# A change to a kernel

A Trainium2 kernel in raw Bass. Each change is traced through the code before it is run; then its result is given, and at the end why.

## The inputs

From the reference program:

~~~python
D_MODEL = 2048
BATCH = 1
SEQ = 256
DEPTH = 1
ATTN_WIDTH = D_MODEL // 2
HEAD_DIM = 64
N_Q_HEADS = ATTN_WIDTH // HEAD_DIM
N_KV_HEADS = 2
GROUP = N_Q_HEADS // N_KV_HEADS
KV_WIDTH = N_KV_HEADS * HEAD_DIM
WINDOW = 128
BLOCK = 128
RNN_WIDTH = D_MODEL - ATTN_WIDTH
RNN_HEAD_DIM = 128
N_RNN_HEADS = RNN_WIDTH // RNN_HEAD_DIM
CHUNK = 64
MIX_WIDTH = ATTN_WIDTH + RNN_WIDTH
D_FF = 4 * D_MODEL
IN_WIDTH = ATTN_WIDTH + 2 * KV_WIDTH + 4 * RNN_WIDTH
SPLITS = tuple(int(s) for s in np.cumsum([ATTN_WIDTH, KV_WIDTH, KV_WIDTH,
                                           RNN_WIDTH, RNN_WIDTH, RNN_WIDTH]))
EPS = 1e-6
DEPTH_2 = 2
MIX = D_MODEL
D_MLA = MIX // 2
D_CONV = MIX - D_MLA
N_HEADS = 8
NOPE_DIM = 128
ROPE_DIM = 64
V_DIM = D_MLA // N_HEADS
QK_DIM = NOPE_DIM + ROPE_DIM
Q_LORA = 512
KV_LORA = 256
ROPE_THETA = 10000.0
Q_BLOCK = 128
CONV_K = 31
IN_COLS = Q_LORA + KV_LORA + ROPE_DIM + D_MLA + 2 * D_CONV + D_CONV
_drawn_inputs = setup_inputs
def setup_inputs(seed=0):
    out = dict(first_inputs(seed))
    for name, value in second_inputs(seed + 1).items():
        if name != "x":
            out[name + "_2"] = value
    return out
def setup_inputs(seed=0):
    import zlib
    import numpy as np
    out = dict(_drawn_inputs(seed))
    spreads = {}
    factors = {'rnn_lb_logits': 8.0,
     'ada_b_2': 4.919,
     'norm_g_2': 3.803,
     'q_lat_g_2': 8.0,
     'kv_lat_g_2': 8.0,
     'q_norm_g_2': 8.0,
     'k_norm_g_2': 8.0,
     'glu_b_2': 8.0,
     'dw_b_2': 8.0,
     'conv_ln_g_2': 5.493,
     'conv_ln_b_2': 8.0,
     'b_pw_2': 8.0}
    for name, (base, spread) in spreads.items():
        noise = np.random.default_rng([zlib.crc32(name.encode()), seed]).standard_normal(out[name].shape)
        drawn = base * np.exp(spread * noise) if base else spread * noise
        out[name] = __import__('jax').numpy.asarray(drawn.astype(out[name].dtype))
    for name, factor in factors.items():
        out[name] = (out[name] * factor).astype(out[name].dtype)
    return out
~~~

## The kernel

This version passes the check below. Parts that the changes do not touch are left out, as marked.

~~~python
from contextlib import ExitStack
import numpy as np
import concourse.bass as bass
from concourse import mybir
F32 = mybir.dt.float32
F32R = mybir.dt.float32r
U32 = mybir.dt.uint32
I32 = mybir.dt.int32
ACT = mybir.ActivationFunctionType
ALU = mybir.AluOpType
AX = mybir.AxisListType
EPS = 1e-6
NRAW = 4
TAPS = (4, 3)
ADA_OUT = 8
NHL = 4
# ... lines 17 to 20 left out
    at, out = 0, {}
# ... lines 22 to 64 left out
        tt = np.array([b * 2 * m + m + i for b in range(64 // m) for i in range(m)])[None, :]
# ... lines 66 to 69 left out
    at, out = 0, {}
# ... lines 71 to 87 left out
    def __init__(self, e, signals):
        self.e, self.signals, self.passed = e, signals, {}
    def wait_ge(self, name, value):
        if self.passed.get(name, 0) < value:
            self.passed[name] = value
            self.e.wait_ge(self.signals[name], value)
class Course:
    def __init__(self, chunks, split, adaptive):
        self.chunks, self.split, self.adaptive = chunks, split, adaptive
        self.halves = [(i, k0, min(2, nk - k0), w, k0 + 2 >= nk) for i, (kind, _, nk, w, *_) in enumerate(chunks)
                       if kind == "w" for k0 in range(0, nk, 2)]
        self.strands, self.half, self.cut, self.opened = [], 0, 0, 0
        self.turn, self.held = 0, None
    def small_bank(self):
        self.turn += 1
        if 4 + self.turn % 4 == self.held:
            self.turn += 1
        return 4 + self.turn % 4
    def start(self, strand):
        self.strands.append(strand)
        return strand
    def beat(self, n=1):
        for strand in list(self.strands):
            for _ in range(n):
# ... lines 112 to 119 stand in the diff
            elif self.cut < self.half + NHL:
# ... lines 121 to 126 stand in the diff
        for j in range(n.first, n.first + n.count):
            _, _, nk, w, _ = self.halves[j]
            assert j == self.half and w == n.width and j < self.cut
# ... lines 130 to 136 stand in the diff
    def tap_steps(self, L, c0):
        yield range(4)
# ... lines 139 to 142 left out
            n, turn = n + k, turn + 1
    def drain(self, *strands):
# ... lines 145 to 153 stand in the diff
        for n in ("w_in2", "w_q_up", "w_kv_up", "w_pw", "w_out2"):
            sizes[f"{n}_{layer}"] = sizes[n]
    chunks, order = [], []
    adaptive = [(layer, third, k) for layer in range(2) for third in range(3) for k in range(16)]
    turn = 0
    def weights(tensor, which, k0=0, k1=None, pair=None):
        nonlocal turn
        kts, widths = sizes[tensor]
        for g in which:
            w = widths[g]
            order.append((tensor, g, k0, k1 or kts, kts, w, turn % 2 if pair is None else pair))
            turn += pair is None
            for k in range(k0, k1 or kts, 4):
                nk = min(4, kts - k)
                a = kts * 128 * sum(widths[:g]) + k * 128 * w
                chunks.append(("w", t[tensor][a:a + 128 * nk * w].rearrange("(p w) -> p w", p=128), nk, w))
    def spread(n, *parts):
        n0 = len(chunks)
        for tensor, which in parts:
            weights(tensor, which)
        fresh = chunks[n0:]
        del chunks[n0:]
        for q, c in enumerate(fresh):
            chunks.append(c)
            for _ in range((q + 1) * n // len(fresh) - q * n // len(fresh)):
                layer, third, k = adaptive.pop(0)
                at = 128 * (48 * layer + 16 * third + k)
# ... lines 181 to 189 stand in the diff
        weights(f"w_in2_{layer}", (5, 4))
        weights(f"w_q_up_{layer}", range(3))
        weights(f"w_in2_{layer}", (6, 7, 8, 9))
# ... lines 193 to 200 left out
    group, first, stored, taken, before = {}, 0, 0, 0, {}
    for tensor, g, k0, k1, kts, w, pair in order:
# ... lines 203 to 218 stand in the diff
    return chunks, group
# ... lines 220 to 226 stand in the diff
    "rope_v rope_t up_relu up_sq up_h up_l "
# ... lines 228 to 234 stand in the diff
    m = {}
    def sb(c, name, shape, dt=F32):
        m[name] = c.enter_context(nc.sbuf_tensor(name, shape, dt))
    sb(ctx, "X", [128, 2, 2048])
    sb(ctx, "HTh", [128, 16, 256], F32R)
    sb(ctx, "HTl", [128, 16, 256], F32R)
# ... lines 241 to 247 left out
    sb(ctx, "CN", [128, nconst])
    sb(ctx, "Y", [128, 2, 2048])
# ... lines 250 to 254 left out
    sb(ctx, "ST", [128, 64])
    sb(ctx, "MODC", [128, 2, 3, 16])
    for i in range(8):
        m[f"PS{i}"] = ctx.enter_context(nc.psum_tensor(f"PS{i}", [128, 512], F32))
    sb(ctx, "VT", [128, 4, 256])
# ... lines 260 to 281 left out
    with ExitStack() as c:
        sb(c, "GB1", [128, 2048])
        sb(c, "SJ", [128, 512])
# ... lines 285 to 290 stand in the diff
        sb(c, "KV", [128, 3, 256])
        with ExitStack() as d:
# ... lines 293 to 298 left out
                sb(f, "GT", [128, 2048])
                sb(f, "OH", [128, 8, 256], F32R)
                sb(f, "OL", [128, 8, 256], F32R)
# ... lines 302 to 316 left out
def views(m):
    col, place = columns()[0], constant_places()[0]
    def pk(name):
        a, n = col[name]
        return m["PK"][:, a:a + n]
    def cn(name):
        a, n = place[name]
        return m["CN"][:, a:a + n]
    return pk, cn
def bc_tok(v, n):
# ... lines 327 to 335 stand in the diff
    pe = Queue(e, signals)
    pk, cn = views(m)
    ident, ones = cn("ident"), cn("ones")
    bank = [m[f"PS{i}"] for i in range(8)]
    free = {}
    HTh, HTl, Y, VT = m["HTh"], m["HTl"], m["Y"], m["VT"]
# ... lines 342 to 345 left out
    course = Course(chunks, split, adaptive)
    def small():
        b = course.small_bank()
        if b in free:
            pe.wait_ge(*free[b])
# ... lines 351 to 356 stand in the diff
        if n.pair >= 2 and n.k0 == 0:
            for b in (2 * n.pair, 2 * n.pair + 1):
                pe.wait_ge(*free[b])
        bk = [bank[2 * n.pair], bank[2 * n.pair + 1]]
        kt = n.k0
        for j, nk in course.begin(n):
            wh, wl, w = m[f"WH{j % NHL}"], m[f"WL{j % NHL}"], n.width
            pe.wait_ge("split", j + 1)
            for kk in range(nk):
                pe.wait_ge(*ready(kt))
                first, final = kt == 0, kt == n.kts - 1
                ah, al = act_h(kt), act_l(kt)
                for i in range(cols or 0):
                    sh = wh[:, kk * w + 128 * i:kk * w + 128 * i + 128]
                    sl = wl[:, kk * w + 128 * i:kk * w + 128 * i + 128]
                    out = bk[i // 2][:, 256 * (i % 2):256 * (i % 2) + 256]
# ... lines 373 to 389 stand in the diff
            free[2 * n.pair] = free[2 * n.pair + 1] = n.taken
    def tile_of(name, first=0):
        return lambda kt: m[name][:, first + kt, :]
    hidden = tile_of("HTh"), tile_of("HTl")
    def turn(q):
# ... lines 395 to 407 stand in the diff
    def attention():
        QA, KA, VA, S, PT = m["QA"], m["KA"], m["VA"], m["S"], m["PT"]
# ... lines 410 to 448 left out
        free[b] = ("att_ms", 1)
# ... lines 450 to 487 left out
    def head_outputs():
        HS, SR = m["HS"], m["S"][:, :, 0:256]
# ... lines 490 to 525 left out
    def rope_tables():
        yield
        yield
# ... lines 529 to 551 left out
    def heads(L):
        QP, KV, HS, SQR = m["QP"], m["KV"], m["HS"], m["SQR"]
# ... lines 554 to 631 left out
        while any(strand in course.strands for strand in taps):
# ... lines 633 to 639 left out
        free[b] = ("n_mean", L + 1)
# ... lines 641 to 648 left out
        free[b] = ("n_ms", 2 * L + 1)
# ... lines 650 to 683 left out
    side_h = course.start(head_outputs())
    for g in range(2):
# ... lines 686 to 705 stand in the diff
            products(group[f"w_in2_{L}", g], *hidden, h, cols=4)
        taps = [course.start(convolution(L, 0))]
# ... lines 708 to 728 left out
        mla = tile_of("OH"), tile_of("OL"), lambda kt: ("o_l", 4 * L + kt // 2 + 1)
        for cg in range(2):
            products(group[f"w_out2_{L}", cg, "half"], *mla, rows=(0, 512))
        course.drain(side, norm)
# ... lines 733 to 743 stand in the diff
    pk, cn = views(m)
    ident = cn("ident")
    mask_words = cn("masks").bitcast(U32)
    bank = [m[f"PS{i}"] for i in range(8)]
    X, Y, ST, HTh, HTl, VT = m["X"], m["Y"], m["ST"], m["HTh"], m["HTl"], m["VT"]
    MODC, HS, MXB = m["MODC"], m["HS"], m["MXB"]
    col = columns()[0]
    def tt(name, out, a, b, op):
        return e.tensor_tensor(out, a, b, op).then_inc(signals[name], 1)
# ... lines 753 to 756 left out
    def adaptive(i):
# ... lines 758 to 762 left out
        e.scalar_tensor_tensor(raw[:, :], raw[:, :], 1.0, m["CB"][:, :], ALU.mult, ALU.mult,
                               accum_out=mod[:, k:k + 1]).then_inc(signals["ada"], 1)
        if k == 15:
            a = col[f"ada_b{layer}"][0] + 16 * third
            dve.wait_ge("pk", 16)
            dve.wait_ge("ada", n)
            tt("ada_col", mod, mod, m["PK"][:, a:a + 16], ALU.add)
# ... lines 770 to 797 stand in the diff
            if q < 2:
                dve.wait_ge("ht_h", 16 * q + kt + 1)
                e.scalar_tensor_tensor(HTl[:, kt, :], b[:, 0:256], gain[:, kt:kt + 1], HTh[:, kt, :].bitcast(F32),
                                       ALU.mult, ALU.subtract).then_inc(signals["ht_l"], 1)
            else:
                dve.wait_ge("ht_v", 16 * (q - 2) + kt + 1)
# ... lines 804 to 809 stand in the diff
        RB, OA = MXB, m["QA"]
# ... lines 811 to 983 left out
    def head_outputs():
        HS = m["HS"]
# ... lines 986 to 1019 left out
    def rope_tables():
        COS, SIN, KQ = m["COS"], m["SIN"], MXB
# ... lines 1022 to 1117 left out
    def heads(L):
        KV, HS, SQR, COS, SIN = m["KV"], m["HS"], m["SQR"], m["COS"], m["SIN"]
# ... lines 1120 to 1216 left out
    def channel_norm(L, taps):
        UG, MU, RV = m["UG"], m["R2"], MXB
        while any(strand in course.strands for strand in taps):
# ... lines 1220 to 1223 left out
        e.tensor_scalar(MU[:, :], b[:, 0:256], 1.0 / 1024, None, ALU.mult).then_inc(signals["n_mean"], 1)
# ... lines 1225 to 1232 left out
        e.tensor_scalar(RV[:, :], b[:, 0:256], 1.0 / 1024.0, EPS, ALU.mult, ALU.add).then_inc(signals["n_ms"], 1)
# ... lines 1234 to 1238 left out
        for f in range(0, 8, 2):
            dve.wait_ge("p_h", 8 * L + f // 2 + 1)
            tt("p_l", HTl[:, 8 + f:10 + f, :], UG[:, f:f + 2, :], HTh[:, 8 + f:10 + f, :].bitcast(F32), ALU.subtract)
            yield
    def gate_rows(L):
# ... lines 1244 to 1271 stand in the diff
    course.group(group["w_in", 0])
    side_a = course.start(attention())
# ... lines 1274 to 1290 left out
    for q, (first, src) in enumerate(((0, m["QA"]), (8, m["FR"]))):
        for i in (0, 4):
# ... lines 1293 to 1331 stand in the diff
            course.group(n)
            dve.wait_ge("half_done", n.done)
            dve.wait_ge("uz", L + 1)
            dve.wait_ge(*group[f"w_in2_{L}", g + 1].taken)
# ... lines 1336 to 1364 left out
        for cg in range(2):
# ... lines 1366 to 1368 left out
        for g in range(2):
# ... lines 1370 to 1378 left out
            op.then_inc(signals["taken"], 1)
            for i in range(4 * g, 4 * g + 4, 2):
                dve.wait_ge("p_h", 8 * L + 4 + i // 2 + 1)
# ... lines 1382 to 1397 stand in the diff
    pk, cn = views(m)
    bank = [m[f"PS{i}"] for i in range(8)]
    X, Y, ST, HTh, HTl, VT = m["X"], m["Y"], m["ST"], m["HTh"], m["HTl"], m["VT"]
    MODC, HS, MXB = m["MODC"], m["HS"], m["MXB"]
    def split(j, i, k0, nk, w, final):
        act.wait_ge(f"raw{i % NRAW}", 16 * (i // NRAW + 1))
        if j >= NHL:
            act.wait_ge("half_done", j - NHL + 1)
        e.activation(m[f"WH{j % NHL}"][:, 0:nk * w], m[f"RAW{i % NRAW}"][:, k0 * w:(k0 + nk) * w],
                     ACT.Copy).then_inc(signals["high"], 1)
    def adaptive(i):
        pass
    course = Course(chunks, split, adaptive)
# ... lines 1411 to 1422 stand in the diff
            gain = pk(("mix_pre", "mlp_pre")[q])
        else:
            act.wait_ge("gc", L + 1)
            act.wait_ge("ada_col", 3 * L + 2)
        for kt in range(16):
            b = small()
            act.wait_ge("turned", 16 * q + kt + 1)
            if q < 2:
                e.activation(HTh[:, kt, :], b[:, 0:256], ACT.Copy, scale=gain[:, kt:kt + 1]).then_inc(
                    signals["ht_h"], 1)
            else:
                e.activation(HTh[:, kt, :], b[:, 0:256], ACT.Identity, scale=ST[:, kt:kt + 1],
                             bias=MODC[:, L, 0, kt:kt + 1])
                if kt >= 4:
# ... lines 1437 to 1444 stand in the diff
        for g in range(2):
            while ("query", g) not in flags:
# ... lines 1447 to 1544 left out
    def head_outputs():
        HS, SR = m["HS"], m["S"][:, :, 0:256]
# ... lines 1547 to 1570 left out
    def rope_tables():
        act.wait_ge("att_out", 8)
        act.wait_ge("r_done", 2)
        e.dma_start(HS[:, :].bitcast(I32), t["positions"].broadcast_to([128, 256])).then_inc(signals["pos"], 16)
        yield
        yield
        act.wait_ge("rope_v", ROPE_STEPS)
        e.activation(m["COS"][:, :], m["COS"][:, :], ACT.Sin)
        e.activation(m["SIN"][:, :], m["SIN"][:, :], ACT.Sin).then_inc(signals["rope_t"], 2)
# ... lines 1580 to 1619 left out
    def heads(L):
        QP, KV, HS, SQR = m["QP"], m["KV"], m["HS"], m["SQR"]
# ... lines 1622 to 1687 left out
        while any(strand in course.strands for strand in taps):
# ... lines 1689 to 1723 left out
    def store_R(n, dst):
        act.wait_ge("half_done", n.done)
        for i in range(2):
            op = e.activation(dst(i), bank[2 * n.pair + i][:, :], ACT.Copy)
        op.then_inc(signals["stored"], 1)
    def store_biased(n, dst, func, bias):
        act.wait_ge("half_done", n.done)
        for f in range(4):
# ... lines 1732 to 1758 stand in the diff
    e.dma_start(m["SINK"][:, :], t["sinks"].broadcast_to([128, 16])).then_inc(signals["sink"], 16)
    QA, KA, VA, FR, QR = m["QA"], m["KA"], m["VA"], m["FR"], m["QR"]
# ... lines 1761 to 1796 left out
    for first, src, name, ready in ((0, QA, "att_out", (4, 8)), (8, FR, "r_done", (1, 2))):
        for i in (0, 4):
            act.wait_ge(name, ready[i // 4])
            e.activation(HTh[:, first + i:first + i + 4, :], src[:, i:i + 4, :], ACT.Copy).then_inc(
                signals["mix_h"], 1)
    act.wait_ge("mix_l", 4)
# ... lines 1803 to 1852 stand in the diff
            n = group[f"w_in2_{L}", g]
# ... lines 1854 to 1893 left out
        for cg in range(2):
            course.group(group[f"w_out2_{L}", cg, "half"])
        course.drain(side, norm)
        for g in range(2):
            course.group(group[f"w_pw_{L}", g])
            for i in range(4 * g, 4 * g + 4, 2):
# ... lines 1900 to 1912 stand in the diff
    nconst = constant_places()[1]
    halves, adaptive, emptied = 0, 0, []
    for kind, _, nk, *_ in chunks:
        if kind == "w":
            halves += (nk + 1) // 2
            emptied.append(("split", halves))
# ... lines 1919 to 1926 stand in the diff
        if i >= NRAW:
            sp.wait_ge(*emptied[i - NRAW])
        e.dma_start(m[f"RAW{i % NRAW}"][:, 0:nk * w], src).then_inc(signals[f"raw{i % NRAW}"], 16)
    for cg in range(4):
# ... lines 1931 to 1941 left out
        signals = {name: ctx.enter_context(nc.semaphore(name)) for name in SIGNALS}
# ... lines 1943 to 1967 left out
        cols = w[:, c:c + n] if order is None else w[:, order[c:c + n]]
# ... lines 1969 to 2003 left out
    pk = np.zeros((128, ncol), np.float32)
    def put(name, v):
        at, n = col[name]
# ... lines 2007 to 2045 left out
~~~

## The check

Each version is built for the chip and then run in the instruction-level simulator with its race detector on. The run must end, and the outputs must be finite and agree with the reference within bounds. A version can fail by a data race, a semaphore race, a deadlock, NaN or inf, wrong values, a read of memory that it has not written, or a refusal by the build. The simulator fills memory that was never written with NaN and refuses most reads of bytes that still belong to an earlier tile.

## Change 1, to the kernel above

~~~diff
--- before.py
+++ after.py
@@ -112,8 +112,8 @@
                 if next(strand, "end") == "end":
                     self.strands.remove(strand)
                     break
-    def cut_ahead(self):
-        while self.opened < len(self.chunks):
+    def cut_ahead(self, most=99):
+        while self.opened < len(self.chunks) and most:
             if self.chunks[self.opened][0] == "a":
                 self.adaptive(self.opened)
                 self.opened += 1
@@ -121,6 +121,7 @@
                 self.split(self.cut, *self.halves[self.cut])
                 self.opened += self.halves[self.cut][-1]
                 self.cut += 1
+                most -= 1
             else:
                 break
     def begin(self, n):
@@ -130,7 +131,8 @@
             yield j, nk
             self.half += 1
             self.beat()
-            self.cut_ahead()
+            if not (n.staggered and j >= n.done - 2):
+                self.cut_ahead()
     def group(self, n):
         for _ in self.begin(n):
             pass
@@ -145,9 +147,10 @@
         while any(s in self.strands for s in strands):
             self.beat()
 class Group:
-    def __init__(self, first, count, k0, kts, width, pair, taken, before):
+    def __init__(self, first, count, k0, kts, width, pair, taken, before, staggered):
         self.first, self.count, self.k0, self.kts, self.width = first, count, k0, kts, width
         self.pair, self.taken, self.before, self.done = pair, taken, before, first + count
+        self.staggered = staggered
 def weight_course(t):
     sizes = weight_groups()
     for layer in range(2):
@@ -181,9 +184,12 @@
                 chunks.append(("a", t["ada_w"][at:at + 128, :], 1, 2048, (layer, third, k)))
     weights("w_in", MIX_ORDER)
     weights("w_out", range(1))
-    spread(ADA_OUT, ("w_out", range(1, 4)))
-    spread(len(adaptive), ("w_up", range(8)), ("w_down", range(4)), ("w_up", range(8, 16)),
-           ("w_down", range(4, 8)))
+    spread(ADA_OUT, ("w_out", range(1, 3)))
+    weights("w_out", (3,))
+    weights("w_up", (0,))
+    spread(len(adaptive), ("w_up", range(1, 8)), ("w_down", range(4)), ("w_up", range(8, 16)),
+           ("w_down", range(4, 7)))
+    weights("w_down", (7,))
     for layer in range(2):
         weights(f"w_in2_{layer}", (1, 0, 3, 2))
         weights(f"w_kv_up_{layer}", range(4))
@@ -203,16 +209,22 @@
         count = (k1 - k0 + 1) // 2
         mark = None
         if k1 == kts:
-            if tensor[:4] == "w_pw" or tensor[:6] == "w_out2" or (tensor == "w_down" and g >= 4) or (
-                    tensor[:5] == "w_in2" and g in (0, 4)):
+            if tensor[:4] == "w_pw" or (tensor[:5] == "w_in2" and g in (0, 4)):
                 taken += 1
                 mark = ("taken", taken)
+            elif tensor[:6] == "w_out2":
+                mark = ("g_mul", 8 * int(tensor[7]) + 2 * g + 2)
+            elif tensor == "w_out":
+                mark = ("y_gain", 2 * g + 2)
+            elif tensor == "w_down" and g >= 4:
+                mark = ("y_sum", 2 * g - 6)
             elif tensor == "w_up":
                 mark = ("up_relu", 2 * g + 2)
             else:
                 stored += 1
                 mark = ("stored", stored)
-        n = Group(first, count, k0, kts, w, pair, mark, None if k0 else before.get(pair))
+        staggered = (tensor, g) in (("w_out", 3), ("w_down", 7)) or (tensor[:6] == "w_out2" and g == 3)
+        n = Group(first, count, k0, kts, w, pair, mark, None if k0 else before.get(pair), staggered)
         before[pair] = mark
         group[(tensor, g) if k1 == kts else (tensor, g, "half")] = n
         first += count
@@ -220,7 +232,7 @@
 SIGNALS = (
     "raw0 raw1 raw2 raw3 x0 x1 pk id cn c sink gain pos out "
     "high split half_done stored taken ada ada_col c_act "
-    "mean_sum mean root rstd xs turned ht_v ht_h ht_l x_sq x_up mix_h mix_l y_sq y_gain "
+    "warm mean_sum mean root rstd xs turned ht_v ht_h ht_l x_sq x_up x_wide x_row mix_h mix_l tile0 y_sum y_sq y_gain "
     "score score_in top top_neg soft_exp soft_sink soft_add probs pt_mm pt pv oa att_sq att_ss att_ms att_root att_out "
     "ones_row lb lb_sig r_sig r_f r_log r_key r_cum r_last r_att r_diag r_gap r_exp0 r_edge r_cross r_ax "
     "r_diff r_exp r_pair r_level r_head r_out r_sq r_ss r_ms r_root r_wide r_unit r_done "
@@ -228,7 +240,7 @@
     "gc uz taps0 taps1 l_sq l_ss l_rms l_root l_mul l_h l_l "
     "q_rope_sq h_sq h_sum h_rope_sum h_ms h_root h_gain h_rot h_sin h_rope h_wide h_apply "
     "a_score a_in a_top a_exp a_add a_probs a_tp a_pt a_pv a_out o_h o_l "
-    "n_sum n_mean n_sub n_sq n_ss n_ms n_root n_scale n_silu p_h p_l pw g_mm g_row x2"
+    "n_sum n_mean n_sub n_sq n_ss n_ms n_root n_scale n_silu p_h p_l pw g_mm g_row g_mul x2"
 ).split()
 def tiles(nc, ctx):
     ncol, nconst = columns()[1], constant_places()[1]
@@ -285,6 +297,7 @@
     with ExitStack() as c:
         sb(c, "Uh", [128, 32, 256], F32R)
         sb(c, "Ul", [128, 32, 256], F32R)
+        sb(c, "XR", [128, 256])
     with ExitStack() as c:
         sb(c, "UV", [128, 8, 286])
         sb(c, "UG", [128, 8, 256])
@@ -327,9 +340,9 @@
     return v.rearrange("p (o t) -> p o t", o=1).broadcast_to([128, n, 256])
 def flat(v):
     return v.rearrange("p a b -> p (a b)")
+X_LATE = ((), (), (1,), (2,), (3,), (4, 5), (6,), (7,))
 PARTS = (slice(0, 128), slice(128, 384))
-X_SQ = (2, 6, 10, 18)
-SQUARES = ((44, 1), (44, 2), (44, 2), (44, 4))
+TURNED_BY = ((2, 4, 6, 8), (5, 6, 7, 8), (3, 4, 6, 8), (5, 6, 7, 8))
 V4 = "p (h c t) -> p h c t"
 def tensor_program(e, m, signals, plan):
     chunks, group = plan
@@ -351,6 +364,40 @@
         return b
     def mm(b, c0, c1, lhs, rhs, st, sp, rows=slice(0, 128)):
         return e.matmul(bank[b][rows, c0:c1], lhs, rhs, start=st, stop=sp, skip_group_check=True)
+    def row_products(bk, cols, rows, tt, ah, al, wh, wl, at, first, final):
+        c, width = rows
+        sh, sl = ah[:, 128 * tt:128 * tt + 128], al[:, 128 * tt:128 * tt + 128]
+        mh, ml = wh[:, at + c:at + c + width], wl[:, at + c:at + c + width]
+        out = bk[1][:, width * tt:width * tt + width] if cols else bk[tt][:, 0:width]
+        st = first and not (cols and tt)
+        e.matmul(out, sh, mh, start=st, stop=False, skip_group_check=True)
+        e.matmul(out, sh, ml, start=False, stop=False, skip_group_check=True)
+        return e.matmul(out, sl, mh, start=False, stop=final, skip_group_check=True)
+    def staggered(n, act_h, act_l, ready):
+        if n.before:
+            pe.wait_ge(*n.before)
+        if n.pair >= 2:
+            for b in (2 * n.pair, 2 * n.pair + 1):
+                pe.wait_ge(*free[b])
+        bk = [bank[2 * n.pair], bank[2 * n.pair + 1]]
+        def tile(j, nk, tt):
+            for kk in range(nk):
+                kt = 2 * (j - n.first) + kk
+                op = row_products(bk, None, (0, n.width), tt, act_h(kt), act_l(kt), m[f"WH{j % NHL}"],
+                                  m[f"WL{j % NHL}"], kk * n.width, kt == 0, kt == n.kts - 1)
+            return op
+        for j, nk in course.begin(n):
+            pe.wait_ge("split", j + 1)
+            for kk in range(nk):
+                pe.wait_ge(*ready(2 * (j - n.first) + kk))
+            op = tile(j, nk, 0)
+            if j == n.done - 1:
+                op.then_inc(signals["tile0"], 1)
+            if j > n.first:
+                tile(j - 1, 2, 1).then_inc(signals["half_done"], 1)
+        tile(j, nk, 1).then_inc(signals["half_done"], 1)
+        if n.pair >= 2:
+            free[2 * n.pair] = free[2 * n.pair + 1] = n.taken
     def products(n, act_h, act_l, ready, cols=None, rows=None):
         if n.before:
             pe.wait_ge(*n.before)
@@ -373,17 +420,8 @@
                     e.matmul(out, sh, ah, start=first and i % 2 == 0, stop=False, skip_group_check=True)
                     e.matmul(out, sh, al, start=False, stop=False, skip_group_check=True)
                     op = e.matmul(out, sl, ah, start=False, stop=final, skip_group_check=True)
-                if rows:
-                    c, width = rows
-                    for tt in range(2):
-                        sh, sl = ah[:, 128 * tt:128 * tt + 128], al[:, 128 * tt:128 * tt + 128]
-                        mh = wh[:, kk * w + c:kk * w + c + width]
-                        ml = wl[:, kk * w + c:kk * w + c + width]
-                        out = bk[1][:, width * tt:width * tt + width] if cols else bk[tt][:, 0:width]
-                        st = first and not (cols and tt)
-                        e.matmul(out, sh, mh, start=st, stop=False, skip_group_check=True)
-                        e.matmul(out, sh, ml, start=False, stop=False, skip_group_check=True)
-                        op = e.matmul(out, sl, mh, start=False, stop=final, skip_group_check=True)
+                for tt in range(2) if rows else ():
+                    op = row_products(bk, cols, rows, tt, ah, al, wh, wl, kk * w, first, final)
                 kt += 1
             op.then_inc(signals["half_done"], 1)
         if n.pair >= 2:
@@ -395,13 +433,26 @@
         for kt in range(16):
             b = small()
             pe.wait_ge("id", 16)
-            pe.wait_ge("xs", 8 * q + 2 * (kt // 4) + 2)
+            if q == 1:
+                pe.wait_ge("x_up", TURNED_BY[q][kt // 4])
+            else:
+                pe.wait_ge("xs", 8 * (q - (q > 1)) + TURNED_BY[q][kt // 4])
             for tt in range(2):
-                op = e.transpose(bank[b][:, 128 * tt:128 * tt + 128], Y[:, tt, 128 * kt:128 * kt + 128], ident)
+                op = e.transpose(bank[b][:, 128 * tt:128 * tt + 128],
+                                 m["X" if q == 1 else "Y"][:, tt, 128 * kt:128 * kt + 128], ident)
             op.then_inc(signals["turned"], 1)
             free[b] = ("ht_l", 16 * q + kt + 1) if q < 2 else ("ht_v", 16 * (q - 2) + kt + 1)
             if kt % 2:
                 yield
+        if q == 1:
+            yield
+            b = small()
+            pe.wait_ge("rstd", 5)
+            for tt in range(2):
+                op = mm(b, 128 * tt, 128 * tt + 128, m["ST"][:, 54 + tt:55 + tt].broadcast_to([128, 128]), ident,
+                        tt == 0, tt == 1)
+            op.then_inc(signals["x_wide"], 1)
+            free[b] = ("x_row", 1)
     def h_ready(q):
         return lambda kt: ("ht_l", 16 * q + kt + 1)
     flags = set()
@@ -686,20 +737,26 @@
         products(group["w_in", 9 + g], *hidden, h, cols=4)
         flags.add(("late", g))
     course.drain(side_a, side_r, side_h)
-    for cg in range(4):
-        products(group["w_out", cg], *hidden, lambda kt: ("mix_l", kt // 4 + 1), rows=(0, 512))
+    mixed = lambda kt: ("mix_l", kt // 4 + 1)
+    for cg in range(3):
+        products(group["w_out", cg], *hidden, mixed, rows=(0, 512))
+    staggered(group["w_out", 3], *hidden, mixed)
     course.start(turn(1))
+    course.cut_ahead()
     course.beat(2)
-    course.start(rope_tables())
     h = h_ready(1)
     for half in range(2):
+        ready = lambda kt: ("up_l", 16 * half + kt // 2 + 1)
         for g in range(8):
             products(group["w_up", 8 * half + g], *hidden, h, cols=4)
-        for cg in range(4):
-            products(group["w_down", 4 * half + cg], tile_of("Uh"), tile_of("Ul"),
-                     lambda kt: ("up_l", 16 * half + kt // 2 + 1), rows=(0, 512))
+            if half == 0 and g == 0:
+                course.start(rope_tables())
+        for cg in range(3 if half else 4):
+            products(group["w_down", 4 * half + cg], tile_of("Uh"), tile_of("Ul"), ready, rows=(0, 512))
+    staggered(group["w_down", 7], tile_of("Uh"), tile_of("Ul"), ready)
     for L in range(2):
         course.start(turn(2 + L))
+        course.cut_ahead()
         course.beat(2)
         h = h_ready(2 + L)
         for g in (1, 0):
@@ -733,11 +790,12 @@
         for g in range(2):
             products(group[f"w_pw_{L}", g], tile_of("HTh", 8), tile_of("HTl", 8),
                      lambda kt: ("p_l", 8 * L + kt // 2 + 1), cols=4)
-        for cg in range(4):
-            products(group[f"w_out2_{L}", cg], lambda kt: m["OH"][:, kt, :] if kt < 8 else HTh[:, kt - 8, :],
-                     lambda kt: m["OL"][:, kt, :] if kt < 8 else HTl[:, kt - 8, :],
-                     lambda kt: ("o_l", 4 * L + kt // 2 + 1) if kt < 8 else ("p_l", 8 * L + kt // 2 + 1),
-                     rows=(0, 512))
+        both = (lambda kt: m["OH"][:, kt, :] if kt < 8 else HTh[:, kt - 8, :],
+                lambda kt: m["OL"][:, kt, :] if kt < 8 else HTl[:, kt - 8, :],
+                lambda kt: ("o_l", 4 * L + kt // 2 + 1) if kt < 8 else ("p_l", 8 * L + kt // 2 + 1))
+        for cg in range(3):
+            products(group[f"w_out2_{L}", cg], *both, rows=(0, 512))
+        staggered(group[f"w_out2_{L}", 3], *both)
 def vector_program(e, m, signals, plan):
     chunks, group = plan
     dve = Queue(e, signals)
@@ -770,28 +828,30 @@
     course = Course(chunks, split, adaptive)
     def small():
         return bank[course.small_bank()]
-    rows = [0, 0]
-    def row_rstd(slot, first, count, n, *before):
-        s = ST[:, slot:slot + 2]
+    rows = [0, 0, 0]
+    def mean_square(slot, width, first, count, n, *before):
+        s = ST[:, slot:slot + width]
         dve.wait_ge(*before)
-        src = ST[:, first:first + 2]
+        src = ST[:, first:first + width]
         if count > 1:
             rows[0] += 1
-            e.tensor_reduce(s, ST[:, first:first + 2 * count].rearrange("p (t c) -> p t c", t=2), AX.X,
+            e.tensor_reduce(s, ST[:, first:first + width * count].rearrange("p (t c) -> p t c", t=width), AX.X,
                             ALU.add).then_inc(signals["mean_sum"], 1)
             dve.wait_ge("mean_sum", rows[0])
             src = s
         rows[1] += 1
         e.tensor_scalar(s, src, 1.0 / n, EPS, ALU.mult, ALU.add).then_inc(signals["mean"], 1)
-        dve.wait_ge("root", rows[1])
+    def row_rstd(slot, width=1):
+        rows[2] += 1
+        s = ST[:, slot:slot + width]
+        dve.wait_ge("root", rows[2])
         e.reciprocal(s, s).then_inc(signals["rstd"], 1)
-        dve.wait_ge("rstd", rows[1])
+        dve.wait_ge("rstd", rows[2])
+    def scaled(t, *cs):
+        for c in cs:
+            e.tensor_scalar(Y[:, t, 512 * c:512 * c + 512], X[:, t, 512 * c:512 * c + 512], ST[:, 54 + t:55 + t], None,
+                            ALU.mult).then_inc(signals["xs"], 1)
     def turn(q):
-        row_rstd(54, *SQUARES[q], 2048.0, "x_sq", X_SQ[q])
-        for c in range(4):
-            for tt_ in range(2):
-                e.tensor_scalar(Y[:, tt_, 512 * c:512 * c + 512], X[:, tt_, 512 * c:512 * c + 512],
-                                ST[:, 54 + tt_:55 + tt_], None, ALU.mult).then_inc(signals["xs"], 1)
         gain = pk(("mix_pre", "mlp_pre")[q]) if q < 2 else None
         for kt in range(16):
             b = small()
@@ -804,6 +864,12 @@
                 tt("ht_l", HTl[:, kt, :], VT[:, kt % 4, :], HTh[:, kt, :].bitcast(F32), ALU.subtract)
             if kt % 2:
                 yield
+        if q == 1:
+            mean_square(54, 2, 44, 4, 2048.0, "x_sq", 10)
+            row_rstd(54, 2)
+            yield
+            wide.append(small())
+    wide = []
     flags = set()
     def attention():
         S, MX, SM = m["S"], m["MX"], m["SM"]
@@ -1244,28 +1310,48 @@
         for j in range(4):
             course.small_bank()
             yield
-    def rows_gained(n, cg, add, gain, at):
-        bk = [bank[2 * n.pair], bank[2 * n.pair + 1]]
+    def gates(L):
+        dve.wait_ge("ada_col", 3 * L + 2)
+        if L:
+            dve.wait_ge("ht_v", 16)
+        e.scalar_tensor_tensor(ST[:, 0:16], MODC[:, L, 1, :], 1.0, pk(f"norm_g{L}"), ALU.add, ALU.mult).then_inc(
+            signals["gc"], 1)
+    def sums(n, cg, i):
         cols = slice(512 * cg, 512 * cg + 512)
-        if add:
-            dve.wait_ge("half_done", n.done)
-            for i in range(2):
-                op = e.tensor_tensor(Y[:, i, cols], bk[i][:, :], Y[:, i, cols], ALU.add)
-            op.then_inc(signals["taken"], 1)
-        dve.wait_ge("gain", 16 * (2 + cg if add else 1))
-        for i in range(2):
-            dve.wait_ge("y_sq", 2 * at + i + 1)
-            tt("y_gain", Y[:, i, cols], Y[:, i, cols], gain, ALU.mult)
-    def finish_rows(r):
-        row_rstd(42, 32, 4, 2048.0, "y_sq", 8 * r + 8)
-        dve.wait_ge("y_gain", 8 * r + 8)
-        for tt_ in range(2):
-            for c in range(2):
-                x, y = X[:, tt_, 1024 * c:1024 * c + 1024], Y[:, tt_, 1024 * c:1024 * c + 1024]
-                e.scalar_tensor_tensor(x, y, ST[:, 42 + tt_:43 + tt_], x, ALU.mult, ALU.add).then_inc(
-                    signals["x_up"], 1)
+        tt("y_sum", Y[:, i, cols], bank[2 * n.pair + i][:, :], Y[:, i, cols], ALU.add)
+    def gained(r, n, cg, i):
+        cols = slice(512 * cg, 512 * cg + 512)
+        dve.wait_ge("gain", 16 * (2 + cg if r else 1))
+        dve.wait_ge("y_sq", 8 * r + 2 * cg + i + 1)
+        if r:
+            tt("y_gain", Y[:, i, cols], Y[:, i, cols], UR[1], ALU.mult)
+        else:
+            tt("y_gain", Y[:, i, cols], bank[2 * n.pair + i][:, :], m["GB1"][:, cols], ALU.mult)
+    def row_norm(r, n, i):
+        mean_square(42 + i, 1, 32 + 4 * i, 4, 2048.0, "y_sq", 8 * r + 6 + i + 1)
+        gained(r, n, 3, i)
+        row_rstd(42 + i)
+        dve.wait_ge("y_gain", 8 * r + 6 + i + 1)
+    def updated(i, *cs):
+        for c in cs:
+            x, y = X[:, i, 512 * c:512 * c + 512], Y[:, i, 512 * c:512 * c + 512]
+            e.scalar_tensor_tensor(x, y, ST[:, 42 + i:43 + i], x, ALU.mult, ALU.add).then_inc(signals["x_up"], 1)
+    UR = [flat(VT[:, 2 * i:2 * i + 2, :]) for i in range(2)]
+    e.memset(ST[:, 62:63], 1.0).then_inc(signals["warm"], 1)
+    dve.wait_ge("x0", 16)
+    e.scalar_tensor_tensor(Y[:, 0, :], X[:, 0, :], 1.0, X[:, 0, :], ALU.mult, ALU.mult,
+                           accum_out=ST[:, 44:45]).then_inc(signals["x_sq"], 1)
+    mean_square(54, 2, 44, 1, 2048.0, "x_sq", 2)
+    row_rstd(54, 2)
+    for c in range(2):
+        scaled(0, c)
+        scaled(1, c)
     course.start(turn(0))
+    course.cut_ahead(1)
     course.beat()
+    for c in range(2, 4):
+        scaled(0, c)
+        scaled(1, c)
     course.cut_ahead()
     course.beat()
     course.group(group["w_in", 2])
@@ -1293,39 +1379,76 @@
             at = slice(first + i, first + i + 4)
             dve.wait_ge("mix_h", 2 * q + i // 4 + 1)
             tt("mix_l", HTl[:, at, :], src[:, i:i + 4, :], HTh[:, at, :].bitcast(F32), ALU.subtract)
-    for cg in range(4):
-        course.group(group["w_out", cg])
-        rows_gained(group["w_out", cg], cg, False, m["GB1"][:, 512 * cg:512 * cg + 512], cg)
-    finish_rows(0)
+    for cg in range(3):
+        n = group["w_out", cg]
+        course.group(n)
+        for i in range(2):
+            gained(0, n, cg, i)
+    n = group["w_out", 3]
+    course.group(n)
+    for i in range(2):
+        row_norm(0, n, i)
+        updated(i, 0, 1, 2, 3)
     course.start(turn(1))
-    course.beat(2)
-    course.start(rope_tables())
-    UR = [flat(VT[:, 2 * i:2 * i + 2, :]) for i in range(2)]
+    course.beat()
+    course.cut_ahead(1)
+    course.beat()
+    course.cut_ahead()
     for half in range(2):
         for g in range(8):
-            course.group(group["w_up", 8 * half + g])
+            n = group["w_up", 8 * half + g]
+            course.group(n)
+            if half == 0 and g == 0:
+                course.start(rope_tables())
+                dve.wait_ge("x_wide", 1)
+                e.tensor_copy(m["XR"][:, :], wide[0][:, 0:256]).then_inc(signals["x_row"], 1)
+                dve.wait_ge("x_row", 1)
+            dve.wait_ge("half_done", n.done)
+            for i in range(2):
+                e.scalar_tensor_tensor(VT[:, 2 * i:2 * i + 2, :],
+                                       bank[2 * n.pair + i][:, :].rearrange("p (a b) -> p a b", a=2), 0.0,
+                                       bc_tok(m["XR"][:, :], 2), ALU.max, ALU.mult).then_inc(signals["up_relu"], 1)
             for i in range(2):
                 at = slice(4 * g + 2 * i, 4 * g + 2 * i + 2)
-                n = 16 * half + 2 * g + i + 1
-                dve.wait_ge("up_relu", n)
-                tt("up_sq", UR[i], UR[i], UR[i], ALU.mult)
-                dve.wait_ge("up_h", n)
+                dve.wait_ge("up_h", 16 * half + 2 * g + i + 1)
                 tt("up_l", flat(m["Ul"][:, at, :]), UR[i], flat(m["Uh"][:, at, :]).bitcast(F32), ALU.subtract)
         for cg in range(4):
             n = group["w_down", 4 * half + cg]
+            if half and cg == 3:
+                gates(0)
             course.group(n)
-            if half:
-                rows_gained(n, cg, True, UR[1], 4 + cg)
-    finish_rows(1)
+            for i in range(2) if half and cg < 3 else ():
+                if i == 0:
+                    dve.wait_ge("half_done", n.done)
+                    sums(n, cg, 0)
+                    sums(n, cg, 1)
+                gained(1, n, cg, i)
+    dve.wait_ge("tile0", 2)
+    sums(n, 3, 0)
+    row_norm(1, n, 0)
+    updated(0, 0)
+    dve.wait_ge("half_done", n.done)
+    sums(n, 3, 1)
+    updated(0, 1, 2, 3)
+    row_norm(1, n, 1)
+    updated(1, 0, 1)
+    mean_square(54, 1, 44, 4, 2048.0, "x_sq", 14)
+    updated(1, 2, 3)
+    row_rstd(54)
+    scaled(0, 0, 1)
+    mean_square(55, 1, 48, 4, 2048.0, "x_sq", 18)
+    row_rstd(55)
+    scaled(1, 0, 1)
+    for c in range(2, 4):
+        scaled(0, c)
+        scaled(1, c)
     for L in range(2):
-        dve.wait_ge("ada_col", 3 * L + 2)
-        if L:
-            dve.wait_ge("ht_v", 16)
-        e.scalar_tensor_tensor(ST[:, 0:16], MODC[:, L, 1, :], 1.0, pk(f"norm_g{L}"), ALU.add, ALU.mult).then_inc(
-            signals["gc"], 1)
         course.start(turn(2 + L))
-        course.beat(2)
-        dve.wait_ge("x_sq", X_SQ[2 + L])
+        course.beat()
+        course.cut_ahead(1)
+        course.beat()
+        course.cut_ahead()
+        dve.wait_ge("x_sq", 8 * L + 18)
         e.memset(m["UV"][:, :, 0:30], 0.0).then_inc(signals["uz"], 1)
         def glued(g, c0):
             n = group[f"w_in2_{L}", g]
@@ -1382,16 +1505,27 @@
                 tt("p_l", HTl[:, i:2 + i, :], CG[:, i:i + 2, :], HTh[:, i:2 + i, :].bitcast(F32), ALU.subtract)
         for cg in range(4):
             n = group[f"w_out2_{L}", cg]
+            cols = slice(512 * cg, 512 * cg + 512)
+            if cg == 3 and L == 0:
+                gates(1)
             course.group(n)
-            cols = slice(512 * cg, 512 * cg + 512)
-            dve.wait_ge("half_done", n.done)
             dve.wait_ge("g_row", 4 * L + 4)
             for i in range(2):
-                op = e.tensor_tensor(Y[:, i, cols], bank[2 * n.pair + i][:, :], m["GT"][:, cols], ALU.mult)
-            op.then_inc(signals["taken"], 1)
-            dve.wait_ge(*n.taken)
-            for i in range(2):
-                tt("x2", X[:, i, cols], X[:, i, cols], Y[:, i, cols], ALU.add)
+                if cg == 3 and i == 0:
+                    dve.wait_ge("tile0", 3 + L)
+                else:
+                    dve.wait_ge("half_done", n.done)
+                if cg < 3 and i:
+                    continue
+                for t in range(2) if cg < 3 else (i,):
+                    tt("g_mul", Y[:, t, cols], bank[2 * n.pair + t][:, :], m["GT"][:, cols], ALU.mult)
+                for t in range(2) if cg < 3 else (i,):
+                    dve.wait_ge("g_mul", 8 * L + 2 * cg + t + 1)
+                    tt("x2", X[:, t, cols], X[:, t, cols], Y[:, t, cols], ALU.add)
+                if cg == 3 and L == 0:
+                    mean_square(54 + i, 1, 44 + 4 * i, 4, 2048.0, "x_sq", 18 + 7 + i)
+                    row_rstd(54 + i)
+                    scaled(i, 0, 1, 2, 3)
 def scalar_program(e, m, signals, plan, t):
     chunks, group = plan
     act = Queue(e, signals)
@@ -1411,12 +1545,13 @@
     def small():
         return bank[course.small_bank()]
     rows = [0]
-    def row_root(slot):
+    def row_root(slot, width=1):
         rows[0] += 1
         act.wait_ge("mean", rows[0])
-        e.activation(ST[:, slot:slot + 2], ST[:, slot:slot + 2], ACT.Sqrt).then_inc(signals["root"], 1)
+        e.activation(ST[:, slot:slot + width], ST[:, slot:slot + width], ACT.Sqrt).then_inc(signals["root"], 1)
+    def root_table():
+        e.activation(ST[:, 63:64], ST[:, 62:63], ACT.Sqrt)
     def turn(q):
-        row_root(54)
         L = q - 2
         if q < 2:
             act.wait_ge("pk", 16)
@@ -1437,8 +1572,14 @@
                     act.wait_ge("ht_l", 16 * q + kt - 3)
                 e.activation(VT[:, kt % 4, :], b[:, 0:256], ACT.Identity, scale=ST[:, kt:kt + 1],
                              bias=MODC[:, L, 0, kt:kt + 1]).then_inc(signals["ht_v"], 1)
+            for at in X_LATE[kt // 2] if q == 1 and kt % 2 else ():
+                row_square(0, at // 4, at % 4)
             if kt % 2:
                 yield
+        if q == 1:
+            row_root(54, 2)
+            yield
+            course.small_bank()
     flags = set()
     def attention():
         S, MX, SM, PT, OA = m["S"], m["MX"], m["SM"], m["PT"], m["QA"]
@@ -1732,27 +1873,26 @@
             op = e.activation(dst(f), bank[2 * n.pair + f // 2][:, 256 * (f % 2):256 * (f % 2) + 256], func,
                               bias=bias[:, f:f + 1])
         op.then_inc(signals["stored"], 1)
-    def row_squares(n, cg, junk, at):
-        act.wait_ge(*n.taken)
-        for i in range(2):
-            if at or i:
-                act.wait_ge("y_sq", 2 * at + i)
-            e.activation(junk, Y[:, i, 512 * cg:512 * cg + 512], ACT.Square,
-                         accum_out=ST[:, 32 + 4 * i + cg:33 + 4 * i + cg]).then_inc(signals["y_sq"], 1)
-    def finish_rows(r):
-        row_root(42)
-        for tt in range(2):
-            for c in range(2):
-                act.wait_ge("x_up", 4 * r + 2 * tt + c + 1)
-                e.activation(Y[:, tt, 1024 * c:1024 * c + 1024], X[:, tt, 1024 * c:1024 * c + 1024], ACT.Square,
-                             accum_out=ST[:, 44 + 2 * tt + c:45 + 2 * tt + c]).then_inc(signals["x_sq"], 1)
+    def square_sum(src, junk, r, cg, i):
+        if r or cg or i:
+            act.wait_ge("y_sq", 8 * r + 2 * cg + i)
+        e.activation(junk, src, ACT.Square, accum_out=ST[:, 32 + 4 * i + cg:33 + 4 * i + cg]).then_inc(
+            signals["y_sq"], 1)
+    def row_square(r, i, c):
+        at = slice(512 * c, 512 * c + 512)
+        act.wait_ge("x_up", 8 * r + 4 * i + c + 1)
+        e.activation(Y[:, i, at], X[:, i, at], ACT.Square,
+                     accum_out=ST[:, 44 + 4 * i + c:45 + 4 * i + c]).then_inc(signals["x_sq"], 1)
+    e.dma_start(X[:, 1, :], t["x"][0, 128:256, :]).then_inc(signals["x1"], 16)
+    e.dma_start(m["CN"][:, 0:128], t["cn"][:, 0:128]).then_inc(signals["id"], 16)
     e.dma_start(m["PK"][:, :], t["pk"]).then_inc(signals["pk"], 16)
-    e.dma_start(m["CN"][:, 0:128], t["cn"][:, 0:128]).then_inc(signals["id"], 16)
-    for tt in range(2):
-        act.wait_ge(f"x{tt}", 16)
-        e.activation(Y[:, tt, :], X[:, tt, :], ACT.Square, accum_out=ST[:, 44 + tt:45 + tt]).then_inc(
-            signals["x_sq"], 1)
+    act.wait_ge("warm", 1)
+    root_table()
+    act.wait_ge("x1", 16)
+    e.activation(Y[:, 1, :], X[:, 1, :], ACT.Square, accum_out=ST[:, 45:46]).then_inc(signals["x_sq"], 1)
+    row_root(54, 2)
     course.start(turn(0))
+    course.cut_ahead(1)
     course.beat()
     course.cut_ahead()
     course.beat()
@@ -1803,50 +1943,81 @@
     e.dma_start(m["GB1"][:, :], t["mix_post"].broadcast_to([128, 2048])).then_inc(signals["gain"], 16)
     for cg in range(4):
         n = group["w_out", cg]
+        if cg == 3:
+            root_table()
         course.group(n)
-        store_R(n, lambda i: Y[:, i, 512 * cg:512 * cg + 512])
-        row_squares(n, cg, m["SJ"][:, :], cg)
+        for i in range(2):
+            if cg == 3 and i == 0:
+                act.wait_ge("tile0", 1)
+            else:
+                act.wait_ge("half_done", n.done)
+            square_sum(bank[2 * n.pair + i][:, :], m["SJ"][:, :], 0, cg, i)
+            if cg == 3:
+                row_root(42 + i)
         if cg == 0:
             act.wait_ge("c", 16)
             e.activation(m["CB"][:, :], m["CB"][:, :], ACT.Silu).then_inc(signals["c_act"], 1)
-    finish_rows(0)
+    row_square(0, 0, 0)
     course.start(turn(1))
-    course.beat(2)
-    course.start(rope_tables())
+    course.beat()
+    course.cut_ahead(1)
+    course.beat()
+    course.cut_ahead()
     UR = [flat(VT[:, 2 * i:2 * i + 2, :]) for i in range(2)]
     for half in range(2):
         for g in range(8):
             n = group["w_up", 8 * half + g]
             course.group(n)
-            act.wait_ge("half_done", n.done)
+            if half == 0 and g == 0:
+                course.start(rope_tables())
             for i in range(2):
                 at = slice(4 * g + 2 * i, 4 * g + 2 * i + 2)
                 k = 16 * half + 2 * g + i
-                if k >= 2:
-                    act.wait_ge("up_l", k - 1)
-                e.activation(UR[i], bank[2 * n.pair + i][:, :], ACT.Relu).then_inc(signals["up_relu"], 1)
+                act.wait_ge("up_relu", k + 1)
+                e.activation(UR[i], UR[i], ACT.Square).then_inc(signals["up_sq"], 1)
                 act.wait_ge("up_sq", k + 1)
                 if half:
                     act.wait_ge("half_done", group["w_down", 3].done)
                 e.activation(flat(m["Uh"][:, at, :]), UR[i], ACT.Copy).then_inc(signals["up_h"], 1)
         for cg in range(4):
             n = group["w_down", 4 * half + cg]
+            cols = slice(512 * cg, 512 * cg + 512)
             if half:
                 act.wait_ge("up_l", 32)
                 act.wait_ge("y_gain", 8 + 2 * cg)
-                e.dma_start(UR[1], t["mlp_post"][:, 512 * cg:512 * cg + 512].broadcast_to([128, 512])).then_inc(
-                    signals["gain"], 16)
+                e.dma_start(UR[1], t["mlp_post"][:, cols].broadcast_to([128, 512])).then_inc(signals["gain"], 16)
+                if cg == 3:
+                    root_table()
                 course.group(n)
-                row_squares(n, cg, UR[0], 4 + cg)
+                for i in range(2) if cg < 3 else ():
+                    act.wait_ge("y_sum", 2 * cg + i + 1)
+                    square_sum(Y[:, i, cols], UR[0], 1, cg, i)
             else:
                 course.group(n)
-                store_R(n, lambda i: Y[:, i, 512 * cg:512 * cg + 512])
-    finish_rows(1)
+                store_R(n, lambda i: Y[:, i, cols])
+    act.wait_ge("y_sum", 7)
+    square_sum(Y[:, 0, cols], UR[0], 1, 3, 0)
+    row_root(42)
+    row_square(1, 0, 0)
+    act.wait_ge("y_sum", 8)
+    square_sum(Y[:, 1, cols], UR[0], 1, 3, 1)
+    row_root(43)
+    for c in range(1, 4):
+        row_square(1, 0, c)
+    row_square(1, 1, 0)
+    row_square(1, 1, 1)
+    row_root(54)
+    row_square(1, 1, 2)
+    row_square(1, 1, 3)
+    row_root(55)
     CG = Y[:, 1, :].rearrange("p (h t) -> p h t", h=8)
     MG = Y[:, 0, :].rearrange("p (h t) -> p h t", h=8)
     for L in range(2):
         course.start(turn(2 + L))
-        course.beat(2)
+        course.beat()
+        course.cut_ahead(1)
+        course.beat()
+        course.cut_ahead()
         UV, UG, QN, QP, KN, KV, V2 = (m[k] for k in ("UV", "UG", "QN", "QP", "KN", "KV", "V2"))
         glu = pk(f"glu_b{L}")
         def conv_gate(g, f0):
@@ -1900,13 +2071,16 @@
                 act.wait_ge(*group[f"w_pw_{L}", g].taken)
                 e.activation(HTh[:, i:2 + i, :], CG[:, i:i + 2, :], ACT.Copy).then_inc(signals["p_h"], 1)
         for cg in range(4):
+            if cg == 3 and L == 0:
+                root_table()
             course.group(group[f"w_out2_{L}", cg])
-            if L == 0:
-                cols = slice(512 * cg, 512 * cg + 512)
-                for i in range(2):
-                    act.wait_ge("x2", 2 * cg + i + 1)
-                    e.activation(Y[:, i, cols], X[:, i, cols], ACT.Square,
-                                 accum_out=ST[:, 44 + 4 * i + cg:45 + 4 * i + cg]).then_inc(signals["x_sq"], 1)
+            cols = slice(512 * cg, 512 * cg + 512)
+            for i in range(2) if L == 0 else ():
+                act.wait_ge("x2", 2 * cg + i + 1)
+                e.activation(Y[:, i, cols], X[:, i, cols], ACT.Square,
+                             accum_out=ST[:, 44 + 4 * i + cg:45 + 4 * i + cg]).then_inc(signals["x_sq"], 1)
+                if cg == 3:
+                    row_root(54 + i)
 def sync_program(e, m, signals, plan, t):
     chunks, group = plan
     sp = Queue(e, signals)
@@ -1919,8 +2093,7 @@
         else:
             adaptive += 1
             emptied.append(("ada", adaptive))
-    for tt in range(2):
-        e.dma_start(m["X"][:, tt, :], t["x"][0, 128 * tt:128 * tt + 128, :]).then_inc(signals[f"x{tt}"], 16)
+    e.dma_start(m["X"][:, 0, :], t["x"][0, 0:128, :]).then_inc(signals["x0"], 16)
     for i, (_, src, nk, w, *_) in enumerate(chunks):
         if i == NRAW:
             e.dma_start(m["CN"][:, 128:nconst], t["cn"][:, 128:nconst]).then_inc(signals["cn"], 16)
~~~

### Trace

1. Hunks in order.
 - `cut_ahead(most)`; `begin` skips it near the end of a staggered group; `Group.staggered`.
 - Chunk order: w_out 3, w_up 0 and w_down 7 lose their interleaved adaptive chunks.
 - Marks: w_out uses `y_gain`, w_down 4..7 `y_sum`, w_out2 `g_mul`.
 - Signals added: `warm x_wide x_row tile0 y_sum g_mul`. New tile `XR` [128,256].
 - PE: `row_products`, `staggered`, `TURNED_BY`, turn(1) transposing X, and a `x_wide` matmul guarded by `rstd`.
 - DVE: `mean_square` split from `row_rstd`, `scaled`, `gained`, `row_norm`, `updated`, relu times `XR`.
 - ACT: `root_table`, `row_root(slot, width)`, squares read from PSUM, `row_square`.
 - SP: only x0; x1 moves to the ACT queue.

2. Staggered groups. Could a split wait for a half that PE has not released? For w_out 3 with `done` = D, the last `cut_ahead` follows j = D-3, so half = D-2 and cut reaches D+2. The last split is index D+1 and waits for `half_done` D-2. PE signals half D-3 after tile 0 of half D-2, whose split is earlier still. Tile 1 of half j-1 reads `WH{(j-1) % 4}`, and its overwriter waits for `half_done` j. No cycle arises here.

3. PSUM banks in w_out. ACT squares `bank[2 * n.pair + i]` and DVE multiplies the same bank. `dve.wait_ge("y_sq", 8 * r + 2 * cg + i + 1)` holds DVE until the ACT read has finished. For cg = 3, ACT reads bank i = 0 after `tile0` 1, while PE writes the other bank of the pair. The next user of the pair waits for `y_gain` 2g+2, after both readers. The Trainium skill's PSUM page makes two engines on one bank and quadrant a collision; these waits exclude it.

4. Marks. `y_sum` counts 1..8 in the second half only, and 2g-6 gives 2, 4, 6, 8 for g = 4..7. `g_mul` 8L+2g+2 gives 2..8, then 10..16. `"w_out2_0"[7]` is the layer digit. `taken` loses the w_out2 and w_down increments together with their marks. These agree.

5. `xs` and `x_up`. Turn 0: the order is (0,c),(1,c), so 2,4,6,8 is right. Turn 1: `x_up` 1..4 is tile 0 and 5..8 tile 1, so 5+c is right. Turn 2: xs 9,10 for tile 0, 11,12 for tile 1, then 13..16 alternating; the waits 11,12,14,16 are right. Turn 3: 17..20 and 21..24, waits 21..24. All close.

6. `x_sq`. The start gives 2, one from DVE and one from ACT. Round 0 has `row_square(0, 0, 0)` plus seven from `X_LATE`, reaching 10, which turn(1) waits for. Round 1 runs 11..18, with 14 after the four of tile 0. Layer 0 runs 19..26, where 25 and 26 match `18 + 7 + i`. Closed.

7. Strand lengths in turn(1). PE yields 8 times, then once more, then takes `small()`. DVE yields 8 times, runs `mean_square` and `row_rstd`, yields, then takes `small()`. ACT yields 8 times, runs `row_root`, yields, then `course.small_bank()`. The two beats before w_up 0 and its eight halves make ten beats, so the tenth resumption, in w_up 0's last half, runs the `x_wide` matmul. The bank turn is equal on the three engines.

8. The `x_wide` matmul: stationary `ST[:, 54 + tt:55 + tt].broadcast_to([128, 128])`, moving `ident`, so out[m, n] is the rstd of token n in every partition. The first matmul's `start` clears the bank's bits, so the second, on other columns, overwrites. The values are as meant.

9. Its guard is `pe.wait_ge("rstd", 5)`. Which increment is the fifth? Each `row_rstd` call gives one, whatever its width: `e.reciprocal(s, s).then_inc(signals["rstd"], 1)`.
 - Before `course.start(turn(0))`: `row_rstd(54, 2)` gives 1.
 - `row_norm(0, n, 0)` gives 2 and `row_norm(0, n, 1)` gives 3.
 - turn(0) calls none, because its tail is under `if q == 1`.
 - turn(1): `row_rstd(54, 2)` gives 4.
 - The fifth is in `row_norm(1, n, 0)`, after w_down 7.
 ACT's side agrees: `row_root` runs once at the start, twice for w_out 3, and once in turn(1), four in all.

10. Could an omitted line add one? `row_rstd` changes its signature in this diff, from `(slot, first, count, n, *before)` to `(slot, width=1)`; an old-style omitted call would not fit it. `rows[2]` also serves as the value for `dve.wait_ge("rstd", rows[2])`, which gives a correct wait only if these calls are the sole increments. The other strands have their own names, such as `r_root`, `att_root` and `n_root`. No printed line supplies a fifth in time.

11. Following the wait. PE's tenth beat belongs to the last half of w_up 0, and PE stops there, after that half's `half_done` increment. DVE finishes its strand with `rstd` at 4, leaves `course.group(n)` for w_up 0, starts rope_tables and stops at `dve.wait_ge("x_wide", 1)`. That increment sits on the PE matmul behind the wait. DVE cannot reach `row_norm(1, n, 0)`, the source of `rstd` 5. ACT stops at `act.wait_ge("up_relu", k + 1)` with k = 0, which DVE would write after the `XR` copy. All three are stuck on every schedule.

12. Can a race come first? `XR` is written only after `x_wide`. `row_square(0, 0, 0)` overwrites Y after `x_up` 1, which follows DVE's read of those columns. The other X_LATE squares likewise wait for their own `x_up`, while PE and ACT only read X in turn(1). DVE's junk in `Y[:, 0, :]` is finished before `scaled`, by the `x_sq` 2 wait. ACT's `root_table` reads `ST[:, 62:63]` after `warm` 1 and writes column 63, which no printed line reads. Nothing earlier in the printed lines fails.

13. New operands. Relu reads one PSUM tensor and the broadcast `XR` in SBUF, so a single PSUM input. `gained(0)` also has one PSUM input and GB1 in SBUF. `XR` adds 1 KiB per partition to the Uh/Ul scope; the total cannot be formed from the printed lines.

14. Forecast: the run should hang in the last half of w_up 0. PE waits for a fifth `rstd` while DVE, holding the count at four, waits for PE's `x_wide`. The cycle is independent of timing and precedes anything later. The remaining doubt is an unseen `rstd` increment, which the changed signature makes unlikely.

Verdict before the run: it deadlocks (chance of passing: 4 in 100).

### Result

The version deadlocked.

~~~text
DeadlockException: Deadlock detected!
simulate(): machine quiescent with 18 timeline(s) still parked — deadlock:
  Core 0: DVE waits for PE, PE waits for DVE.
  Core 0: DVE is stuck at I-14884 (TensorCopy, kernel.py:1404): x_wide (Sem134) is 0 and must be >= 1. PE I-3178 (Matmult, kernel.py:366) would add 1, but comes 1 instruction after I-3177, where PE is stuck.
  Core 0: PE is stuck at I-3177 (Matmult, kernel.py:366): rstd (Sem126) is 4 and must be >= 5. DVE I-15746 (Reciprocal, kernel.py:848) would add 1, but comes 444 instructions after I-14884, where DVE is stuck; 5 more instructions would add to it.
  Core 0: PL is stuck at I-21440 (EventSemaphore): barrier_Pool_Activati
~~~

## Trying a fix

Step 9 found this fault, and step 11 its cycle. In the message, PE is I-3177, held by `pe.wait_ge("rstd", 5)` at 4. DVE is I-14884, the `XR` copy, waiting for `x_wide`, which PE's I-3178 would raise. The fifth `rstd`, I-15746, comes 444 instructions later. The wait needs four.

~~~diff
--- before.py
+++ after.py
@@ -448,5 +448,5 @@
             yield
             b = small()
-            pe.wait_ge("rstd", 5)
+            pe.wait_ge("rstd", 4)
             for tt in range(2):
                 op = mm(b, 128 * tt, 128 * tt + 128, m["ST"][:, 54 + tt:55 + tt].broadcast_to([128, 128]), ident,
~~~

The fourth `rstd` is the reciprocal that fills `ST[:, 54:56]` in turn(1), so the matmul still reads finished values, and DVE reaches it without PE's `x_wide`. No later reciprocal touches these columns before `x_row`. The patch adds no signal, tile or instruction. The risk is a second fault that the deadlock hid: the new `XR` path, the staggered groups of `w_down` and `w_out2`, and left-out lines have not yet run. Chance of passing: 77 in 100.

The patched version passed the check.

The pass confirms that the fourth `rstd` is enough for the `x_wide` matmul, and that the later groups meet no failure in the check; the patched version was not run on a chip. The patch cures the fault. It keeps the wait on the reciprocal that writes columns 54 and 55, adds no order and gives up no overlap or part of the change. The printed code shows no other place to mend.

## Why change 1 failed

The rule is that a counted wait must not name an increment that lies behind its own result; it comes from the code and is confirmed by the message. Before the change PE waited for no `rstd`: its transposes waited for `xs`, which DVE raised after the reciprocal and without anything that PE does behind that wait. A chip would hang too (not run): the Trainium skill's page on hangs names unsatisfiable semaphore waits as a usual cause.

The trace in hindsight. Steps 9 and 11 decided it, and the message confirms both. Step 10 rested on omitted lines: the result settles that doubt, since the count stood at exactly four. The message's "5 more instructions" also fit the printed code: after the named Reciprocal come `row_norm(1, n, 1)`, `row_rstd(54)`, `row_rstd(55)` and two in layer 0. The printed part of the message names no stuck ACT, so ACT's place in step 11 stands on the code alone. The patched version shows that the accesses closed in steps 2 to 6 and 12 met no failure in the check.

To carry over. When a change splits or adds calls that share one counting semaphore, list every increment in program order and check that the value waited for covers the needed write, and that none of the increments it counts lies behind a wait for the waiter's result.
